# A change to a kernel

A Trainium2 kernel in Tile. Each change is traced through the code before it is run; then its result is given, and at the end why.

## The inputs

From the reference program:

~~~python
D_MODEL = 1024
BATCH = 1
SEQ = 512
DEPTH = 1
D_MIX = D_MODEL
ATTN_WIDTH = D_MIX // 2
HEAD_DIM = 64
N_HEADS = ATTN_WIDTH // HEAD_DIM
CONV_WIDTH = D_MIX - ATTN_WIDTH
CONV_GROUPS = CONV_WIDTH // HEAD_DIM
CONV_K = 31
D_IN = 3 * ATTN_WIDTH + N_HEADS + 2 * CONV_WIDTH
D_FF = int(math.ceil((8 * D_MODEL / 3) / 256) * 256)
Q_BLOCK = 128
N_MOD = 6
EPS = 1e-6
DEPTH_2 = 2
N_A_LAYERS = DEPTH_2 // 2
N_B_LAYERS = DEPTH_2 - N_A_LAYERS
M_EXPAND = 2
M_D_INNER = M_EXPAND * D_MODEL
M_HEADDIM = 64
M_HEADS = M_D_INNER // M_HEADDIM
M_GROUPS = 4
M_D_STATE = 128
M_D_CONV = 4
M_CHUNK = 128
M_CONV_DIM = M_D_INNER + 2 * M_GROUPS * M_D_STATE
M_IN_DIM = 2 * M_D_INNER + 2 * M_GROUPS * M_D_STATE + M_HEADS
SB_HEAD_DIM = 64
SB_HEADS = D_MODEL // SB_HEAD_DIM
SB_WIDTH = SB_HEADS * SB_HEAD_DIM
SB_BLOCK = 128
_drawn_inputs = setup_inputs
def setup_inputs(seed=0):
    out = dict(first_inputs(seed))
    for name, value in second_inputs(seed + 1).items():
        if name != "x":
            out[name + "_2"] = value
    return out
def setup_inputs(seed=0):
    import zlib
    import numpy as np
    out = dict(_drawn_inputs(seed))
    spreads = {}
    factors = {'conv_b': 8.0,
     'conv_ln_g': 3.706,
     'conv_ln_b': 8.0,
     'mix_pre_g': 2.847,
     'mix_post_g': 3.576,
     'ffn_pre_g': 2.721,
     'ffn_post_g': 4.053,
     'ada_b': 3.491,
     'ada_b_2': 4.789,
     'norm_g_2': 2.669,
     'm_conv_b_2': 8.0,
     'm_d_2': 11.914,
     'm_norm_g_2': 4.145,
     'kv_ada_b_2': 8.0,
     'kv_norm_g_2': 8.0}
    for name, (base, spread) in spreads.items():
        noise = np.random.default_rng([zlib.crc32(name.encode()), seed]).standard_normal(out[name].shape)
        drawn = base * np.exp(spread * noise) if base else spread * noise
        out[name] = __import__('jax').numpy.asarray(drawn.astype(out[name].dtype))
    for name, factor in factors.items():
        out[name] = (out[name] * factor).astype(out[name].dtype)
    return out
~~~

## The kernel

This version passes the check below. Parts that the changes do not touch are left out, as marked.

~~~python
from contextlib import ExitStack
from itertools import zip_longest
import concourse.bass as bass
import concourse.tile as tile
from concourse import mybir
from concourse._compat import with_exitstack
F32 = mybir.dt.float32
F32R = mybir.dt.float32r
I32 = mybir.dt.int32
BF16 = mybir.dt.bfloat16
AF = mybir.ActivationFunctionType
ALU = mybir.AluOpType
AX = mybir.AxisListType
P = 128
S = 512
D = 1024
NT = S // P
KD = D // P
EPS = 1e-6
# ... lines 20 to 25 stand in the diff
    def __init__(self, w, k0, nk, c0, nc, big=False):
        self.src = w[k0 * P : (k0 + nk) * P, c0 : c0 + nc].rearrange("(k p) c -> p k c", p=P)
        self.nk, self.nc, self.big = nk, nc, big
        self.parts = None
# ... lines 30 to 36 stand in the diff
        self.nk, self.nc = nk, nc
class Out:
    def __init__(self, b, w, ktiles, acts, big=()):
        self.b, self.acts, self.ktiles = b, acts, ktiles
        self.units = [b.add(Unit(w, k, 1, 0, D, big=i in big)) for i, k in enumerate(ktiles)]
# ... lines 42 to 44 left out
    def split(self, p):
        nc = self.b.nc
        sp = self.sp[p] = self.b.big(F32R)
        for i in (0, 1):
            a = self.acts(self.ktiles[2 * p + i])
            nc.scalar.copy(sp[:, i, :], a)
            nc.vector.tensor_tensor(sp[:, 2 + i, :], a, sp[:, i, :].bitcast(F32), ALU.subtract)
    def steps(self, ts, ks, ahead=()):
        ahead = list(ahead)
        def step(t, hf, i):
            b = self.b
            if t not in self.pss:
                self.pss[t] = [b.psum("pa" if t < 2 else "ps") for _ in range(2)]
            if i // 2 not in self.sp:
                self.split(i // 2)
            wh, wl = b.take(self.units[i])
            if ahead and ahead[0] not in self.sp:
                self.split(ahead.pop(0))
            sp, j = self.sp[i // 2], i % 2
            tb, cs = slice(t * P, (t + 1) * P), slice(hf * 512, hf * 512 + 512)
            b.mm3(self.pss[t][hf], sp[:, j, tb], sp[:, 2 + j, tb], wh[:, 0, cs], wl[:, 0, cs], i == 0, i == self.n - 1)
            if t == NT - 1 and hf == 1:
                b.drop(self.units[i])
        return [lambda t=t, hf=hf, i=i: step(t, hf, i) for t in ts for hf in (0, 1) for i in ks]
    def rest(self, i0):
        steps = []
        for i in range(i0, self.n - 2, 2):
            steps += self.steps(range(NT), (i, i + 1), (i // 2 + 1,))
        return steps
class Body:
    def __init__(self, ctx, tc, A, out):
# ... lines 76 to 78 left out
        self.rawp = pool("rawp", NRAW)
        self.whip = pool("whip", NRING)
        self.wlop = pool("wlop", NRING)
        self.bp = pool("bp", 2)
# ... lines 83 to 85 left out
        self.junkp = pool("junkp", 1)
        self.ps = pool("ps", 4, space=bass.MemoryType.PSUM)
        self.uid = 0
        self.lo_n = 0
        self.lo_pool = (1, 2)
# ... lines 91 to 96 stand in the diff
            e = str(i.engine)
            if e in prev:
                self.tc.add_manual_dep(i, prev[e].name, mybir.DependencyInfo(
                    mybir.DependencyClass.NoSync, mybir.DependencyReason.DATA), reason="order")
            prev[e] = i
    def run(self, *lists):
        order = [((i + 0.5) / len(l), n, f) for n, l in enumerate(lists) for i, f in enumerate(l)]
        for _, _, f in sorted(order, key=lambda o: o[:2]):
            f()
            self.pump()
# ... lines 107 to 109 left out
    def psum(self, tag="ps"):
        return self.ps.tile([P, 512], F32, tag=tag, name=self.nm(tag))
    def w512(self, dt=F32):
        return self.wk.tile([P, 512], dt, tag="w512", name=self.nm("w"))
    def big(self, dt=F32):
        return self.lp.tile([P, 4, 512], dt, tag="big", name=self.nm("b"))
# ... lines 116 to 118 left out
    def add(self, u):
        self.plan.append(u)
        if isinstance(u, Unit):
            n = self.rate
            self.plan += self.sums[:n]
            self.sums = self.sums[n:]
        return u
    def load(self, upto=None):
        while self.nload < (len(self.plan) if upto is None else upto) and self.nraw < NRAW:
            u = self.plan[self.nload]
            t = self.rawp.tile([P, 1024], F32, tag="raw", name=self.nm("raw"))
            u.raw = t[:, : u.nk * u.nc]
            self.nc.sync.dma_start(u.raw.rearrange("p (k c) -> p k c", k=u.nk), u.src)
            self.nload += 1
            self.nraw += 1
    def split(self, u):
        nc = self.nc
        n = u.nk * u.nc
        if u.big:
            b = self.big(F32R).rearrange("p a b -> p (a b)")
# ... lines 139 to 143 left out
        nc.scalar.copy(hi[:, :n], u.raw)
# ... lines 145 to 148 left out
        r = lambda t: t[:, :n].rearrange("p (k c) -> p k c", k=u.nk)
        u.parts = r(hi), r(lo)
    def advance(self):
        if self.nsplit == len(self.plan):
            return False
# ... lines 154 to 159 stand in the diff
        if isinstance(u, Sums):
            u.f(u.raw)
        else:
# ... lines 163 to 173 stand in the diff
        assert self.plan[self.nsplit] is u, "the plan's order"
        self.load()
        self.nsplit += 1
        return u.raw.rearrange("p (k c) -> p k c", k=u.nk)
    def drop_raw(self):
        self.nraw -= 1
    def drop(self, *us):
        self.ring -= sum(not u.big for u in us)
    def mm3(self, ps, lh, ll, rh, rl, first, last):
        mm = self.nc.tensor.matmul
        mm(ps, lhsT=lh, rhs=rh, start=first, stop=False)
        mm(ps, lhsT=lh, rhs=rl, start=False, stop=False)
        mm(ps, lhsT=ll, rhs=rh, start=False, stop=last)
    def proj_f(self, w, c0, ncol, act, evac):
        steps = []
        for u0 in range(0, ncol, 256):
            un = min(256, ncol - u0)
            kk = 4 if un > 128 else KD
            units = [self.add(Unit(w, k0, kk, c0 + u0, un)) for k0 in range(0, KD, kk)]
            for j0 in range(0, un, P):
                box = []
                def step(k, j0=j0, m=min(P, un - j0), kk=kk, un=un, u0=u0, units=units, box=box):
                    if k == 0:
                        box.append(self.psum("pa"))
                    wh, wl = self.take(units[k // kk])
                    a = act()
                    self.mm3(box[0][:m, :], wh[:, k % kk, j0 : j0 + m], wl[:, k % kk, j0 : j0 + m],
                             a[0][k // 4][:, k % 4, :], a[1][k // 4][:, k % 4, :], k == 0, k == KD - 1)
                    if j0 + m == un and k % kk == kk - 1:
                        self.drop(units[k // kk])
                    if k == KD - 1:
                        evac((u0 + j0) // P, box[0])
                steps += [lambda k=k, f=step: f(k) for k in range(KD)]
        return steps
    def proj_t(self, w, c0, act, evac, first=False):
        units = [self.add(Unit(w, k0, 2, c0, 512, big=first and k0 < 4)) for k0 in range(0, KD, 2)]
        pss = {}
        def step(t, k):
            if k == 0:
                pss[t] = self.psum("pa")
            a = act()
            wh, wl = self.take(units[k // 2])
            tb = slice(t * P, (t + 1) * P)
            self.mm3(pss[t], a[0][k // 4][:, k % 4, tb], a[1][k // 4][:, k % 4, tb], wh[:, k % 2, :], wl[:, k % 2, :],
                     k == 0, k == KD - 1)
            if t == NT - 1 and k % 2 == 1:
                self.drop(units[k // 2])
            if k == KD - 1:
                evac(t, pss[t])
        if first:
            return [[lambda t=t, k=k: step(t, k) for k in range(KD)] for t in range(NT)]
        return [lambda t=t, k=k + i: step(t, k) for k in range(0, KD, 2) for t in range(NT) for i in (0, 1)]
    def consts(self):
# ... lines 227 to 234 left out
        self.ones = t([P, P], F32, "ones")
# ... lines 236 to 254 left out
        nc.gpsimd.affine_select(out=self.U, in_=self.ones, pattern=[[1, P]], base=0, channel_multiplier=-1,
# ... lines 256 to 264 left out
    def rows_to_cols(self, rows, name):
# ... lines 266 to 273 left out
        def f():
            ps = self.psum()
# ... lines 276 to 278 left out
    def bcast_row(self, row):
        t = self.bp.tile([P, D], F32, tag="bc", name=self.nm("bc"))
        self.nc.sync.dma_start(t, row.partition_broadcast(P))
        return t
    def ada_sums(self, w, c0, c, fin):
        nc = self.nc
        box = {}
# ... lines 286 to 291 stand in the diff
                    nc.vector.tensor_scalar(acc, raw, ck, None, ALU.mult)
# ... lines 293 to 299 stand in the diff
        nc = self.nc
        def fin(acc):
            ps = self.psum()
            for j in range(KD):
                nc.tensor.matmul(ps[:, j : j + 1], lhsT=acc[:, j * P : (j + 1) * P], rhs=self.ones[:, 0:1],
                                 start=True, stop=True)
            g = self.cp.tile([P, KD], F32, name=name, tag=name)
            b = self.v[bias]
            if gain is None:
                nc.vector.tensor_tensor(g, ps[:, :KD], b, ALU.add)
            else:
# ... lines 311 to 338 stand in the diff
        box = {}
        def step(hf, k0, u):
            hs = slice(hf * 512, hf * 512 + 512)
            def f():
                if hf == 0 and k0 == 0:
                    box["G"] = self.bcast_row(grow)
                if k0 == 0:
                    box["ps"] = self.psum("pa")
                    box["b"] = self.w512()
                    nc.sync.dma_start(box["b"][0:1, :], brow[:, hs])
                raw = self.take_raw(u)
                ps = box["ps"]
                for k in (0, 1):
                    nc.tensor.matmul(ps, lhsT=c[:, k0 + k : k0 + k + 1].to_broadcast([P, P]), rhs=raw[:, k, :],
                                     start=k0 + k == 0, stop=False)
                self.drop_raw()
                if k0 == KD - 2:
                    nc.tensor.matmul(ps, lhsT=self.ones[0:1, :], rhs=box["b"][0:1, :], start=False, stop=True)
                    g = box["G"][:, hs]
                    nc.vector.tensor_tensor(g, ps, g, ALU.mult)
                    self.mods[name] = box["G"]
            return f
        return [[step(hf, k0, self.add(Raw(w, k0, 2, c0 + hf * 512, 512))) for k0 in range(0, KD, 2)]
                for hf in (0, 1)]
# ... lines 363 to 365 left out
    def rstd2(self, a, b, y):
        nc = self.nc
        e, m, q, r, u = (self.small() for _ in range(5))
        return [
            lambda: nc.vector.tensor_scalar(e, a, EPS, None, ALU.add),
            lambda: nc.scalar.activation(q, b, AF.Sqrt, bias=e),
            lambda: nc.vector.tensor_scalar(m, b, e, 0.5, ALU.add, ALU.mult),
# ... lines 373 to 376 left out
    def rsqrt(self, m, new):
# ... lines 378 to 380 left out
        nc.vector.tensor_scalar(y.bitcast(I32), i.bitcast(I32), -1, 0x5F3759DF, ALU.mult, ALU.add)
# ... lines 382 to 389 left out
    def block(self, t, pss, gate, norm, mod=None, h=None, keep=None):
# ... lines 391 to 393 left out
        hs = [slice(0, 512), slice(512, 1024)]
# ... lines 395 to 430 left out
        def f():
            G, Sh = (self.mods[n] for n in mod)
# ... lines 433 to 449 left out
    def boundary(self, out, gate, norm, mod, h, first, keep=None):
# ... lines 451 to 468 left out
    def log1p_exp(self, x, n):
# ... lines 470 to 479 left out
        for d in (15.0, 13.0, 11.0, 9.0, 7.0, 5.0, 3.0):
            nc.vector.scalar_tensor_tensor(p, p, 1.0 / d, q, ALU.add, ALU.mult)
        nc.vector.scalar_tensor_tensor(p, p, 1.0, s, ALU.add, ALU.mult)
        nc.vector.tensor_scalar(p, p, 2.0, None, ALU.mult)
        return p
    def stack(self, hi, lo, src, r, scale=None):
        nc = self.nc
        if scale is None:
            nc.scalar.copy(hi, src[r : r + 64, :])
# ... lines 489 to 492 left out
    def stack_q(self, qs, src, e):
        h, l = slice(64 * e, 64 * e + 64), slice(64 - 64 * e, 128 - 64 * e)
        self.stack(qs[h, :], qs[l, :], src, 64 * e, 0.125)
    def stack_k(self, ks, kx, src, e):
        nc = self.nc
        h, l = slice(64 * e, 64 * e + 64), slice(64 - 64 * e, 128 - 64 * e)
        self.stack(ks[h, :], ks[l, :], src, 64 * e)
        nc.scalar.copy(kx[l, :], src[64 * e : 64 * e + 64, :])
        nc.vector.tensor_copy(kx[h, :], ks[l, :].bitcast(F32))
    def qk(self, ps, qs, ks, kx, t, mask, extra=None):
        nc = self.nc
        N = (t + 1) * P
        tb = slice(t * P, N)
        nc.tensor.matmul(ps[:, :N], lhsT=qs[:, tb], rhs=ks[:, :N], start=True, stop=False)
        nc.tensor.matmul(ps[:, tb], lhsT=self.identb, rhs=mask, start=False, stop=False)
        if extra is not None:
            nc.tensor.matmul(ps[:, :N], lhsT=extra[0], rhs=extra[1][:, :N], start=False, stop=False)
        nc.tensor.matmul(ps[:, :N], lhsT=qs[:, tb], rhs=kx[:, :N], start=False, stop=True)
# ... lines 511 to 513 left out
    def pv(self, Ps, v, c0, done, scale=None, tag="pa"):
        nc = self.nc
        box, pts = {}, {}
        def mms(t, e):
            po = box["po"]
            for s in range(t + 1):
                c = c0 + 64 * e
                nc.tensor.matmul(po[:, t * P + 64 * e : t * P + 64 * e + 64], lhsT=pts[t, e][:, s * P : (s + 1) * P],
                                 rhs=v[:, s, c : c + 64], start=s == 0, stop=s == t)
        def trans(t, e):
            if t == 0 and e == 0:
                box["po"] = self.psum(tag)
            N = (t + 1) * P
            ps = self.psum()
            p = Ps()[e][t]
# ... lines 529 to 535 stand in the diff
            if scale is None:
                nc.scalar.copy(o, po)
            else:
                nc.vector.tensor_tensor(o.rearrange("p (a d) -> p a d", d=64), po.rearrange("p (a d) -> p a d", d=64),
                                        scale().unsqueeze(2).to_broadcast([P, 8, 64]), ALU.mult)
        def back():
            o = box["o"]
            ps = self.psum()
            for t in range(NT):
                nc.tensor.transpose(ps[:, t * P : (t + 1) * P], o[:, t * P : (t + 1) * P], self.ident)
# ... lines 546 to 557 stand in the diff
        nc, A = self.nc, self.A
        w = A["w_in"][0]
        act = lambda: self.h
        h = self.h = self.new_h()
        got = {}
        keep = lambda n: lambda j, ps: got.__setitem__(n, ps)
        cu = []
        for k in range(KD):
            u = Unit(w, k, 1, 0, D)
            u.src = w[k * P : (k + 1) * P, 1544:2568].rearrange("(k p) (b c) -> p (k b) c", p=P, b=2)[:, :, 0:384]
            u.nk, u.nc = 2, 384
            cu.append(self.add(u))
        self.sums = (self.ada_cols(A["ada_w"][0], 4 * D, self.c1, "bG2", "gG2", "G2")
# ... lines 571 to 580 stand in the diff
                X.append(self.big(F32R))
                if not Y:
                    Y.append(self.big(F32R))
                for e in (0, 1):
                    self.stack_q(X[-1][:, e, :], ps, e)
            def ek(j, ps, i=i):
                for e in (0, 1):
                    self.stack_k(X[-1][:, 2 + e, :], Y[0][:, 2 * (i % 2) + e, :], ps, e)
            Q.append((self.proj_f(w, i * P, P, act, eq), self.proj_f(w, 512 + i * P, P, act, ek)))
        g1 = self.ada_pe(A["ada_w"][0], 2 * D, A["ada_b"][:, 2 * D : 3 * D], A["mix_post_g"], self.c1, "g1")
        y, at = [], []
        out = Out(self, A["w_o"][0], [4, 5, 6, 7, 0, 1, 2, 3],
                  lambda k: at[0][:, k, :] if k < 4 else y[0][:, k - 4, :])
        assert not self.sums
        yield
        taps, ptaps = [], []
        y.append(self.big())
        us = self.big()
        yc = y[0]
        def conv(ct, val, gate):
            sg = self.w512()
            nc.scalar.activation(sg, gate, AF.Sigmoid)
            u = us[:, ct, :]
            nc.vector.tensor_tensor(u, val, sg, ALU.mult)
            def tap(d):
                wc = self.conv_w[:, (30 - d) * 4 + ct : (30 - d) * 4 + ct + 1]
                acc = yc[:, ct, d:]
# ... lines 608 to 614 stand in the diff
                        nc.scalar.mul(p, u[:, : S - d], wc)
                        nc.gpsimd.tensor_tensor(acc, acc, p, ALU.add)
                return f
            tap(0)()
            return [tap(d) for d in range(1, 31)]
        def some(l, n):
            r, l[:n] = l[:n], []
            return r
        self.startup()
        acc = [self.psum("pa" if j < 4 else "ps") for j in range(6)]
        self.lo_pool = (1, 1)
        self.first_h(0)
        for k in range(KD):
# ... lines 628 to 630 left out
            for ct in range(3):
                if ct == 1 and side:
                    self.first_cols(k + 1, side)
                for b in range(2):
                    cs = slice(ct * P, ct * P + P)
                    self.mm3(acc[2 * ct + b], wh[:, b, cs], wl[:, b, cs], h[0][k // 4][:, k % 4, :],
                             h[1][k // 4][:, k % 4, :], k == 0, k == KD - 1)
            if k + 2 < KD:
                self.pump()
            if k == 4:
# ... lines 641 to 652 stand in the diff
        hl = self.w512(F32R)
        nc.gpsimd.memset(hl.bitcast(F32), 0.0)
        lf = self.small_f = self.w512()[:, :32]
        def f1():
            ps = self.psum()
# ... lines 658 to 661 left out
        def f2():
            ps = self.psum()
            for c in range(NT):
                for b in range(c + 1):
                    nc.tensor.matmul(ps[:8, c * P : (c + 1) * P], lhsT=lf[:, 8 * b : 8 * b + 8],
                                     rhs=self.U if b == c else self.ones, start=b == 0, stop=b == c)
            nc.scalar.mul(hl[0:8, :], ps[:8, :], -1.0)
            nc.vector.scalar_tensor_tensor(hl[32:40, :], ps[:8, :], -1.0, hl[0:8, :].bitcast(F32),
# ... lines 670 to 676 stand in the diff
        pr = {}
        def scores(i):
            pr[i] = Ps, rs, ri = self.probs(), self.small(8), self.small(8)
            def step(t, e):
                N = (t + 1) * P
                hh = 2 * i + e
                ps = self.psum()
                self.qk(ps, X[i][:, e, :], X[i][:, 2 + e, :], Y[0][:, 2 * (i % 2) + e, :], t, self.mask_le,
                        (self.E[:, hh : hh + 1].to_broadcast([P, P]), hl))
                nm = self.small()
                nc.vector.reduce_max(nm, ps[:, :N], AX.X, negate=True)
                nc.scalar.activation(Ps[e][t], ps[:, :N], AF.Exp, bias=nm,
                                     accum_out=rs[:, 2 * t + e : 2 * t + e + 1])
                if t == NT - 1 and e == 1:
                    nc.vector.reciprocal(ri, rs)
            return [lambda t=t, e=e: step(t, e) for t in range(NT) for e in (0, 1)]
        def attend(i, tag="pa"):
# ... lines 694 to 704 stand in the diff
            for ct in range(4):
                nc.tensor.matmul(mu, lhsT=self.ones, rhs=yc[:, ct, :], start=ct == 0, stop=ct == 3)
            for ct in range(4):
                nc.vector.scalar_tensor_tensor(yc[:, ct, :], mu, -1.0 / 512.0, yc[:, ct, :], ALU.mult, ALU.add)
        def square(ct):
            sq = self.w512()
            nc.scalar.activation(sq, yc[:, ct, :], AF.Square)
            if ct == 0:
                box["var"] = self.psum()
            nc.tensor.matmul(box["var"], lhsT=self.ones, rhs=sq, start=ct == 0, stop=ct == 3)
        def factor():
            m = self.w512()
            nc.vector.tensor_scalar(m, box["var"], 1.0 / 512.0, EPS, ALU.mult, ALU.add)
            box["r"] = self.rsqrt(m, self.w512)
        def scale(ct):
            nc.vector.tensor_tensor(yc[:, ct, :], yc[:, ct, :], box["r"], ALU.mult)
            nc.scalar.activation(yc[:, ct, :], yc[:, ct, :], AF.Silu, scale=self.v_ln_g[:, ct : ct + 1],
# ... lines 722 to 729 stand in the diff
        self.lo_pool = (1, 2)
        self.boundary(out, lambda: self.mods["g1"], True, ("G2", "S2"), act, self.first["ffn"])
    def ffn(self):
        nc, A = self.nc, self.A
# ... lines 734 to 741 left out
        def eut(t, ps):
            nc.vector.tensor_tensor(gt[t], ps, gt[t], ALU.mult)
            pt = self.psum()
            for j in range(4):
                nc.tensor.transpose(pt[:, j * P : (j + 1) * P], gt[t][:, j * P : (j + 1) * P], self.ident)
            nc.scalar.copy(g[0][:, :, t * P : (t + 1) * P], pt.rearrange("p (j c) -> p j c", j=4))
        self.first["ffn"] = self.proj_t(w, 0, act, egt, first=True)
        self.sums = (self.ada_row(A["ada_w"][0], 5 * D, A["ada_b"][:, 5 * D : 6 * D], A["ffn_post_g"], self.c1, "g2")
                     + self.ada_cols(a2[0], D, self.c2, "bGm", "gGm", "Gm")
                     + self.ada_cols(a2[0], 0, self.c2, "bSm", None, "Sm")
                     + self.ada_cols(kw, D, self.c2, "bGk", "gGk", "Gk")
                     + self.ada_cols(kw, 0, self.c2, "bSk", None, "Sk"))
        ut = self.proj_t(w, F, act, eut)
        main = []
        for u0 in range(512, F, 256):
# ... lines 757 to 760 left out
            def eu(j, ps, gs=gs, u0=u0):
                i = u0 // P + j
                if i // 4 == len(g):
                    g.append(self.big())
                nc.vector.tensor_tensor(g[i // 4][:, i % 4, :], ps, gs[j], ALU.mult)
            main += self.proj_f(w, u0, 256, act, eg) + self.proj_f(w, F + u0, 256, act, eu)
        out = Out(self, A["w_ffn_out"][0], list(range(F // P)), lambda k: g[k // 4][:, k % 4, :])
        assert not self.sums
        yield
        g.append(self.big())
        self.run(ut)
        self.run(main)
        self.run(out.rest(0))
        self.h = self.new_h()
        self.boundary(out, lambda: self.mods["g2"], True, ("Gm", "Sm"), act, self.first["mamba"])
    def mamba(self):
# ... lines 777 to 781 left out
        got, z, xsT, BC, yT = {}, {}, {}, [], []
# ... lines 783 to 789 left out
        def conv(idx, dst):
            def f(j, ps):
                i = idx + j
                cv = self.w512()
                nc.scalar.activation(cv, ps, AF.Identity, scale=mw()[:, 72 + i : 73 + i], bias=mb()[:, i : i + 1])
                for d in (1, 2, 3):
                    m = (3 - d) * 24 + i
                    nc.vector.scalar_tensor_tensor(cv[:, d:], ps[:, : S - d], mw()[:, m : m + 1], cv[:, d:],
                                                   ALU.mult, ALU.add)
                nc.scalar.activation(dst(j), cv, AF.Silu)
            return f
# ... lines 801 to 816 left out
        main = [pxbc(0)]
# ... lines 818 to 868 left out
        def ssd(g):
            box = {}
            B, C = lambda: BC[0][:, 2 * (g % 2), :], lambda: BC[0][:, 2 * (g % 2) + 1, :]
            hs = slice(8 * g, 8 * g + 8)
            q = lambda n, c: hb(QT[:, n, 32 * c + 8 * g : 32 * c + 8 * g + 8])
            cs_ = [slice(c * P, (c + 1) * P) for c in range(NT)]
            def scores():
                ps = self.psum()
                for cs in cs_:
                    nc.tensor.matmul(ps[:, cs], lhsT=B()[:, cs], rhs=C()[:, cs], start=True, stop=True)
                box["sc"] = self.w512()
                nc.scalar.copy(box["sc"], ps)
# ... lines 881 to 936 left out
            def gate(c):
# ... lines 938 to 950 left out
            def trans(c):
# ... lines 952 to 955 left out
                nc.scalar.copy(yT[g][:, :, cs_[c]], ps.rearrange("p (j c) -> p j c", j=4))
            L = lambda f, *a: lambda: f(*a)
            s = [scores, bt, L(xs, 0), L(state, 0)]
# ... lines 959 to 967 left out
            e = [L(gate, c) for c in range(NT)] + [factor, L(norm, 0)]
# ... lines 969 to 971 left out
        for g in range(3):
            s, e = ssd(g)
            self.run(main[g + 1], s + e)
        s, e = ssd(3)
        self.run(main[4], s)
        self.run(out.steps((0, 1), range(4), (0, 1)), e)
        self.run(out.steps((2, 3), range(4), (2,)))
        self.run(out.rest(4))
        self.h = self.new_h()
        self.xnT = [self.big(), self.big()]
        self.boundary(out, lambda: self.mods["gm"], False, ("Gk", "Sk"), act, self.first["sb"], lambda: self.xnT)
    def sb(self):
# ... lines 984 to 986 left out
        vs, ks, ots, X, Y, zt = [], [], [], [], [], {}
        def ev(hf):
            def f(t, ps):
                if t == 0:
                    vs.append(self.big())
                nc.scalar.copy(vs[hf][:, t, :], ps)
            return f
        def ek(j, ps):
            if j % 4 == 0:
                ks.append(self.big())
            nc.scalar.copy(ks[j // 4][:, j % 4, :], ps)
        self.first["sb"] = self.proj_t(kw, 1024, act, ev(0), first=True)
        self.sums = self.ada_row(A["ada_w_2"][1], 2 * D, A["ada_b_2"][1:2, 2 * D :], None, self.c2, "gs")
        pv1 = self.proj_t(kw, 1024 + 512, act, ev(1))
        pk = self.proj_f(kw, 0, D, act, ek)
# ... lines 1002 to 1015 stand in the diff
            Q.append((self.proj_f(qw, i * P, P, act, eq), self.proj_f(qw, D + i * P, P, act, ez)))
        out = Out(self, A["sb_out_w_2"][0], list(range(8)), lambda k: ots[k // 4][:, k % 4, :], big=(4, 5, 6, 7))
        assert not self.sums
        yield
        self.run(pv1)
        h4 = [[None, None], [None, None]]
        def mod(k):
            if k % 4 == 0:
                for i in (0, 1):
                    h4[i][k // 4] = self.big(F32R)
            g, s = self.mods["Gs"][:, k : k + 1], self.mods["Ss"][:, k : k + 1]
            y = self.w512()
            nc.scalar.activation(y, self.xnT[k // 4][:, k % 4, :], AF.Identity, scale=g, bias=s)
# ... lines 1029 to 1035 left out
        def scores(i):
            Ps = pr[i] = self.probs()
            def step(t, e):
                N = (t + 1) * P
                ps = self.psum()
                self.qk(ps, X[i][:, e, :], X[i][:, 2 + e, :], Y[0][:, 2 * (i % 2) + e, :], t, self.mask_lt)
                pr_, R = Ps[e][t], self.w512()
                nc.scalar.activation(R[:, :N], ps[:, :N], AF.Sigmoid, scale=-1.0)
                nc.scalar.activation(pr_, ps[:, :N], AF.Sigmoid)
                nc.vector.tensor_tensor_scan(R[:, 0:N][:, ::-1], R[:, 0:N][:, ::-1], R[:, 0:N][:, ::-1], 1.0,
                                             ALU.mult, ALU.bypass)
                nc.gpsimd.tensor_tensor(pr_[:, : N - 1], pr_[:, : N - 1], R[:, 1:N], ALU.mult)
            return [lambda t=t, e=e: step(t, e) for t in range(NT) for e in (0, 1)]
        def attend(i, tag="pa"):
            def done(ps):
                if i % 4 == 0:
# ... lines 1052 to 1060 stand in the diff
        self.run(out.steps((0, 1), (4, 5)), attend(7, "ps"))
        gate = self.mods["gs"]
        fg = self.bcast_row(A["final_g_2"].unsqueeze(0))
        nc.scalar.activation(self.small(), self.ones[:, 0:1], AF.Sqrt, scale=0.0)
        def end(t):
            st = self.block(t, lambda: out.pss[t], lambda: gate, False)
# ... lines 1067 to 1071 left out
            for i in range(2):
                cs = slice(i * 512, i * 512 + 512)
# ... lines 1074 to 1076 left out
        self.run(out.steps((0,), (6, 7)))
        end(0)
        self.run(out.steps((1,), (6, 7)))
        end(1)
        self.run(out.steps((2,), range(8)))
        end(2)
        self.run(out.steps((3,), range(8)))
        end(3)
    def startup(self):
# ... lines 1086 to 1091 left out
        nc.scalar.dma_start(st[8:24, 0:P], rows(ab[:, 0 : 2 * D]))
# ... lines 1093 to 1096 left out
        def ada_raw(k):
            v = self.big().rearrange("p a (k c) -> p (a k) c", c=256)
            for b in (0, 1):
                nc.sync.dma_start(v[:, :, b * P : (b + 1) * P],
                                  aw[:, b * D + k * P : b * D + k * P + P].rearrange("(k p) c -> p k c", p=P))
# ... lines 1102 to 1107 left out
        ps = self.psum()
# ... lines 1109 to 1128 left out
        ps = self.psum()
# ... lines 1130 to 1132 left out
        nc.tensor.matmul(ps, lhsT=self.ones, rhs=dg, start=True, stop=True)
        nc.scalar.copy(R, ps)
        def first_sums(k):
# ... lines 1136 to 1138 left out
            acc = self.w512()[:, :256]
# ... lines 1140 to 1170 left out
        steps = []
# ... lines 1172 to 1231 left out
~~~

## The check

Each version is built for the chip and then run in the instruction-level simulator with its race detector on. The run must end, and the outputs must be finite and agree with the reference within bounds. A version can fail by a data race, a semaphore race, a deadlock, NaN or inf, wrong values, a read of memory that it has not written, or a refusal by the build. The simulator fills memory that was never written with NaN and refuses most reads of bytes that still belong to an earlier tile. Tile gives a tile its slot at its first write; tiles of one tag take their slots in the order in which the code first writes them, while other ready work may be reordered; a deadlock over slots is found when the kernel is built.

## Change 1, to the kernel above

~~~diff
--- before.py
+++ after.py
@@ -20,6 +20,7 @@
 NEG = -1.0e30
 NRAW = 3
 NRING = 4
+LAG = 3
 BOUNDARY = ("m0 a0 b0 c0 m1 a1 m2 n0 e0 c1 a2 r0 f0 m3 n1 e1 c2 a3 p0x r1 f1 p0y n2 e2 c3 r2 f2 p1 "
             "n3 e3 r3 f3 p2 p3")
 class Unit:
@@ -30,7 +31,7 @@
 class Sums:
     def __init__(self, w, k, c0, f):
         self.src = w[k * P : (k + 1) * P, c0 : c0 + D].rearrange("(k p) c -> p k c", p=P)
-        self.nk, self.nc, self.f = 1, D, f
+        self.nk, self.nc, self.f, self.k = 1, D, f, k
 class Raw:
     def __init__(self, w, k0, nk, c0, nc):
         self.src = w[k0 * P : (k0 + nk) * P, c0 : c0 + nc].rearrange("(k p) c -> p k c", p=P)
@@ -91,6 +92,8 @@
         self.plan, self.sums, self.rate = [], [], 1
         self.nload = self.nsplit = self.nraw = self.ring = 0
         self.mods = {}
+        self.delayed = []
+        self.summing = False
     def pin(self):
         prev = {}
         for i in list(self.nc.cur_bb.bb.instructions):
@@ -154,6 +157,8 @@
         u = self.plan[self.nsplit]
         if isinstance(u, Raw) or (isinstance(u, Unit) and not u.big and self.ring == NRING):
             return False
+        if isinstance(u, Sums) and u.k == 0 and self.summing:
+            return False
         self.load()
         self.nsplit += 1
         self.nraw -= 1
@@ -163,11 +168,20 @@
             self.split(u)
         return True
     def pump(self):
+        for d in list(self.delayed):
+            d[0] -= 1
+            if d[0] == 0:
+                self.delayed.remove(d)
+                d[1]()
         if self.advance():
             self.load()
+    def after(self, n, f):
+        self.delayed.append([n, f])
     def take(self, u):
         while u.parts is None:
-            assert self.advance(), "the plan's order"
+            if not self.advance():
+                assert self.delayed, "the plan's order"
+                self.delayed.pop(0)[1]()
         self.load()
         return u.parts
     def take_raw(self, u):
@@ -286,6 +300,7 @@
         def step(k):
             def f(raw):
                 if k == 0:
+                    self.summing = True
                     box["a"] = self.bp.tile([P, D], F32, tag="bc", name=self.nm("acc"))
                 acc, ck = box["a"], c[:, k : k + 1]
                 if k == 0:
@@ -293,7 +308,7 @@
                 else:
                     nc.vector.scalar_tensor_tensor(acc, raw, ck, acc, ALU.mult, ALU.add)
                 if k == KD - 1:
-                    fin(acc)
+                    self.after(16, lambda: fin(acc))
             return f
         return [Sums(w, k, c0, step(k)) for k in range(KD)]
     def ada_cols(self, w, c0, c, bias, gain, name):
@@ -311,28 +326,35 @@
                 nc.vector.scalar_tensor_tensor(g, ps[:, :KD], 1.0, b, ALU.add, ALU.add)
                 nc.vector.tensor_tensor(g, g, self.v[gain], ALU.mult)
             self.mods[name] = g
+            self.summing = False
         return self.ada_sums(w, c0, c, fin)
     def ada_row(self, w, c0, brow, grow, c, name):
         nc = self.nc
         def fin(acc):
             b = [self.w512() for _ in range(2)]
-            for hf in range(2):
-                hs = slice(hf * 512, hf * 512 + 512)
-                nc.sync.dma_start(b[hf][0:1, :], brow[:, hs])
-                nc.vector.tensor_tensor(acc[0:1, hs], acc[0:1, hs], b[hf][0:1, :], ALU.add)
             if grow is not None:
                 G = self.bcast_row(grow)
             else:
                 G = self.bp.tile([P, D], F32, tag="bc", name=self.nm("pl"))
             for hf in range(2):
-                g = G[:, hf * 512 : hf * 512 + 512]
-                ps = self.psum()
-                nc.tensor.matmul(ps, lhsT=self.ones, rhs=acc[:, hf * 512 : hf * 512 + 512], start=True, stop=True)
-                if grow is not None:
-                    nc.vector.tensor_tensor(g, ps, g, ALU.mult)
-                else:
-                    nc.scalar.copy(g, ps)
-            self.mods[name] = G
+                nc.sync.dma_start(b[hf][0:1, :], brow[:, hf * 512 : hf * 512 + 512])
+            def bias():
+                for hf in range(2):
+                    hs = slice(hf * 512, hf * 512 + 512)
+                    nc.vector.tensor_tensor(acc[0:1, hs], acc[0:1, hs], b[hf][0:1, :], ALU.add)
+            def row():
+                for hf in range(2):
+                    g = G[:, hf * 512 : hf * 512 + 512]
+                    ps = self.psum()
+                    nc.tensor.matmul(ps, lhsT=self.ones, rhs=acc[:, hf * 512 : hf * 512 + 512], start=True, stop=True)
+                    if grow is not None:
+                        nc.vector.tensor_tensor(g, ps, g, ALU.mult)
+                    else:
+                        nc.scalar.copy(g, ps)
+                self.mods[name] = G
+                self.summing = False
+            self.after(8, bias)
+            self.after(16, row)
         return self.ada_sums(w, c0, c, fin)
     def ada_pe(self, w, c0, brow, grow, c, name):
         nc = self.nc
@@ -529,7 +551,7 @@
             for s in range(t + 1):
                 nc.tensor.transpose(ps[:, s * P : (s + 1) * P], p[:, s * P : (s + 1) * P], self.ident)
             pts[t, e] = self.w512()
-            nc.scalar.copy(pts[t, e][:, :N], ps[:, :N])
+            (nc.scalar.copy, nc.vector.tensor_copy)[e](pts[t, e][:, :N], ps[:, :N])
         def out():
             o = box["o"] = self.w512()
             po = box["po"]
@@ -546,12 +568,12 @@
             done(ps)
         order = [(t, e) for t in range(NT) for e in (0, 1)]
         steps = []
-        for i in range(10):
+        for i in range(8 + LAG):
             def f(i=i):
                 if i < 8:
                     trans(*order[i])
-                if i >= 2:
-                    mms(*order[i - 2])
+                if i >= LAG:
+                    mms(*order[i - LAG])
             steps.append(f)
         return steps + [out, back]
     def fox(self):
@@ -571,10 +593,10 @@
                      + self.ada_cols(A["ada_w"][0], 3 * D, self.c1, "bS2", None, "S2"))
         c3 = [self.proj_f(w, c0 + 3 * P, P, act, keep(n)) for n, c0 in (("val", 1544), ("gate", 2056))]
         v = []
+        pv = self.proj_t(w, 1024, act, lambda t, ps: nc.scalar.copy(v[0][:, t, :], ps))
         self.rate = 2
-        pv = self.proj_t(w, 1024, act, lambda t, ps: nc.scalar.copy(v[0][:, t, :], ps))
+        pf = self.proj_f(w, 1536, 8, act, keep("f"))
         self.rate = 1
-        pf = self.proj_f(w, 1536, 8, act, keep("f"))
         X, Y, Q = [], [], []
         for i in range(4):
             def eq(j, ps):
@@ -608,7 +630,7 @@
                 def f():
                     if d == 0:
                         nc.scalar.activation(acc, u, AF.Identity, scale=wc, bias=self.v_conv_b[:, ct : ct + 1])
-                    elif ct < 3:
+                    elif ct < 2:
                         nc.vector.scalar_tensor_tensor(acc, u[:, : S - d], wc, acc, ALU.mult, ALU.add)
                     else:
                         p = self.w512()[:, : S - d]
@@ -641,12 +663,14 @@
                 self.later()
         self.rest()
         tp = [conv(ct, acc[2 * ct], acc[2 * ct + 1]) for ct in range(3)]
-        taps += [t for z in zip(*tp) for t in z]
-        self.run(c3[0] + c3[1], some(taps, 12))
-        ptaps += conv(3, got["val"], got["gate"])
+        taps += [t for z in zip(*tp[:2]) for t in z]
+        ptaps += tp[2]
+        self.run(c3[0] + c3[1], some(taps, 10), some(ptaps, 5))
+        tp = conv(3, got["val"], got["gate"])
+        ptaps[:] = [t for z in zip_longest(ptaps, tp) for t in z if t]
         self.lo_pool = (1, 2)
         v.append(self.big())
-        self.run(pv, some(taps, 18), some(ptaps, 8))
+        self.run(pv, some(taps, 20), some(ptaps, 14))
         self.run(pf)
         f = self.w512()
         nc.scalar.activation(f[:8, :], got["f"][:8, :], AF.Identity, bias=self.b_f)
@@ -670,7 +694,7 @@
                                            ALU.mult, ALU.subtract)
         self.run(Q[0][0][:4])
         f1()
-        self.run(Q[0][0][4:] + Q[0][1][:4], some(taps, 5))
+        self.run(Q[0][0][4:] + Q[0][1][:4], some(taps, 5), some(ptaps, 4))
         f2()
         self.run(Q[0][1][4:], some(taps, 3), some(ptaps, 2))
         at.append(self.big())
@@ -694,11 +718,6 @@
             return self.pv(lambda: pr[i][0], v[0], i * P,
                            lambda ps: nc.scalar.copy(at[0][:, i, :], ps), lambda: pr[i][2], tag)
         main = [q for i in range(1, 4) for q in Q[i]] + g1
-        for i in range(4):
-            self.run(main[2 * i], attend(i - 1) if i else [], some(taps, 8), some(ptaps, 3))
-            self.run(main[2 * i + 1], scores(i), some(taps, 5), some(ptaps, 3))
-        for t in taps + ptaps:
-            t()
         box = {}
         def mean():
             mu = self.psum()
@@ -722,8 +741,16 @@
                                  bias=self.v_ln_b[:, ct : ct + 1])
         ln = [mean] + [lambda ct=ct: square(ct) for ct in range(4)] + [factor]
         ln += [lambda ct=ct: scale(ct) for ct in range(4)]
-        self.run(attend(3, "ps"), ln)
-        self.run(out.steps((0, 1), range(4), (0, 1)))
+        idle = [lambda: None]
+        for i in range(3):
+            n = (2, 5, 4)[i]
+            self.run(main[2 * i], attend(i - 1) if i else [], some(taps, n), some(ptaps, 6))
+            self.run(main[2 * i + 1], scores(i) + idle, some(taps, n), some(ptaps, 6))
+        for t in taps + ptaps:
+            t()
+        self.run(main[6], attend(2), ln[:5])
+        self.run(main[7], scores(3) + idle, ln[5:])
+        self.run(out.steps((0, 1), range(4), (0, 1)), attend(3, "ps"))
         self.run(out.steps((2, 3), range(4), (2,)))
         self.run(out.rest(4))
         self.h = self.new_h()
@@ -1002,14 +1029,9 @@
         Q = []
         for i in range(8):
             def eq(j, ps, i=i):
-                X.append(self.big(F32R))
-                if not Y:
-                    Y.append(self.big(F32R))
                 for e in (0, 1):
                     self.stack_q(X[i][:, e, :], ps, e)
             def ez(j, ps, i=i):
-                for e in (0, 1):
-                    self.stack_k(X[i][:, 2 + e, :], Y[0][:, 2 * (i % 2) + e, :], ks[i // 4][:, i % 4, :], e)
                 zt[i] = self.w512()
                 nc.scalar.activation(zt[i], ps, AF.Sigmoid)
                 nc.vector.tensor_tensor(zt[i], ps, zt[i], ALU.mult)
@@ -1052,9 +1074,17 @@
                     ots.append(self.big())
                 nc.vector.tensor_tensor(ots[i // 4][:, i % 4, :], ps, zt[i], ALU.mult)
             return self.pv(lambda: pr[i], vs[i // 4], i % 4 * P, done, None, tag)
-        self.run(Q[0][0] + Q[0][1])
+        def keys(i):
+            def step(e):
+                if e == 0:
+                    X.append(self.big(F32R))
+                    if not Y:
+                        Y.append(self.big(F32R))
+                self.stack_k(X[i][:, 2 + e, :], Y[0][:, 2 * (i % 2) + e, :], ks[i // 4][:, i % 4, :], e)
+            return [lambda: step(0), lambda: step(1)]
+        self.run(Q[0][0] + Q[0][1], keys(0))
         for i in range(7):
-            self.run(Q[i + 1][0], attend(i - 1) if i else [])
+            self.run(Q[i + 1][0], attend(i - 1) if i else [], keys(i + 1))
             self.run(Q[i + 1][1], scores(i))
         self.run(out.steps((0, 1), (0, 1)), attend(6))
         self.run(out.steps((0, 1), (2, 3)), scores(7))
~~~

### Trace

1. The diff, hunk by hunk.
 - `LAG = 3`; `Sums` stores `k`; `Body` gains `delayed` and `summing`.
 - `advance` refuses a `Sums` with `k == 0` while `summing`; `pump` counts down delayed calls; `take` can force them.
 - `ada_sums` delays `fin` by 16 pumps; `ada_row` splits into DMA, `bias` (8) and `row` (16): tags "bc", "w512", "ps".
 - `pv`: `e == 1` copies go to VectorE, and `mms` lags by 3 (tag "w512").
 - `fox`: rates move; conv group 2 goes to GpSimd; tap counts change; `ln` and `attend(3,"ps")` move.
 - `sb`: X, Y and `stack_k` move from `eq`/`ez` into `keys` (tag "big").

2. Do the fox sums still run out? There are 16. The two c3 units take 2, the four `pv` units at rate 1 take 4, the `pf` unit at rate 2 takes 2, and the eight Q units take 8. The total is 16, so `assert not self.sums` holds. The stretch of the plan with these sums ends `Q3q, T6, Q3k, T7`, and `R0` is next.

3. Can `take_raw` meet a blocked head? It asserts `self.plan[self.nsplit] is u`. Just before R0 stands T7, whose k is 7, so the new refusal does not apply. Q3k is taken in the first step of `main[5]`, and over a dozen pumps follow in that run, so T7 is consumed before `main[6]`.

4. Can `take` stall behind a blocked group? For Q0k the head is T0. `advance()` returns False, `self.delayed.pop(0)[1]()` runs the G2 `fin`, `summing` becomes False, and the loop goes on. For an `ada_row`, the first pop runs `fin`, which appends `bias` and then `row`; the next pops run them in that order, and `row` clears the flag. When pumped, they come 8 and 16 later, in the same order.

5. "bc" has two slots. Can three tiles be live? A new `acc` is taken only at k == 0, which waits for the earlier group's `fin` or `row`. In fox, at R0, the live tiles are the S2 `acc` and g1's `G`. In `ffn`, g2's `acc` sits beside g1's `G`; eight sums later, past the boundary, the new `G` takes g1's slot. In `sb`, gs and `fg` are two.

6. A delayed `fin` calls `self.psum()`. Can it land while `Out` holds all four "ps" banks? In fox T7 is consumed in `main[5]`, and `main[6]` brings 4 + 13 + 5 = 22 pumps, above 16, before `out.steps((2,3)...)`. In `ffn`, 40 sums meet 4 + 36 units, so the last sum follows the last main unit. A ring of 4 holds the current pair and the next: the last unit is split about a projection ahead, and 16 steps per projection repay a stall of 16 pumps. Its `fin` falls before `out.rest(0)`. The mamba plan is left out; nothing printed puts a sum that late.

7. Does the longer lag break `out.steps((0, 1), (0, 1)), attend(6)`, where four "pa" tiles of `pss` meet `po`? The out list has 8 steps, and `pss[1][1]` is first written at index 6, position 6.5/8 = 0.8125. `attend` now has 13 steps: its last `mms` is index 10, 10.5/13 = 0.8077, and `out` is index 11, 0.885. Before, these were 0.792 and 0.875. So the PE has every product into `po` queued before it waits for the fifth slot, and the ScalarE copy that frees `po` needs no later matmul. The margin is 0.005, yet the order stands.

8. Are "w512" tiles exhausted? `pts` has four live instead of three. In `main[6]` there are also `hl`, `box["b"]`, `sq` and `o`: eight beside those of `probs()`, against seven before with `p` for `sq`. In `sb` there are two `zt`, four `pts` and `o`: seven beside those of `probs()`. The pool's size is in lines left out, so this cannot be formed into a fault. `b` in `ada_row` is held for 8 pumps and is then read by `bias`, which needs nothing later.

9. Conv. Group 2's taps use `nc.scalar.mul(p, u...)` and then `nc.gpsimd.tensor_tensor(acc, acc, p)`, all in SBUF; the Trainium skill's PSUM page bars GpSimd from PSUM only, and `u` was already evacuated. Taps: 10 + 20 + 5 + 3 + 4 + 10 + 8 = 60 of 60. Ptaps: 5 + 14 + 4 + 2 + 36 = 61, covering 60. `zip_longest` keeps each group's order and drops None. The leftover loop runs before `ln[:5]`, so `mean` reads finished rows.

10. Reordered fox tail. `ln[5:]` ends in the run of `main[7]`. The following `out.steps((0, 1), range(4), (0, 1))` uses ktiles 4 to 7, which are `y`, so `at` is not needed while `attend(3)` runs beside it. The first split of `at` is `(2,)` in the next run. `out` holds four "pa" banks, and `attend(3,"ps")` uses `po` and transposes in "ps". `var` holds one "ps" bank from `square(0)` to `factor`, leaving three for the one-at-a-time scores. `scores(3)` sets `pr[3]` before `attend(3)`.

11. `keys` in `sb`: is X[i] there before `eq` writes? With 16 steps, `keys(0)` falls at 0.25 and 0.75 and `eq` at 7.5/16 = 0.469. Later, `eq` falls at 0.9375 of an 8-step list, after both keys. `scores(i)` comes in a later run, so all q and k slices are written. `keys(i+1)` writes Y slices last read by `scores(i-1)`, an earlier run, and Tile orders that. X[i+1] takes a slot when X[i-1] is already dead; the peak of h4 4, vs 2, ks 2, X 2, Y 1, ots 1 = 12 is unchanged.

12. The VectorE copy in `pv` reads one PSUM tensor and writes fp32 SBUF, which that page allows; Tile orders its bank against the transposes.

13. Weighing: no certain fault was met. The riskiest access is the fifth "pa" tile beside `po` in `attend(6)`, closed by `mms` ending at 0.8077 before 0.8125. What remains is slot pressure in "w512" and the unprinted mamba plan. The forecast is a pass.

Verdict before the run: it passes the check (chance of passing: 77 in 100).

### Result

The version passed the check.

## Why change 1 passed

A near version deadlocked:

~~~text
DeadlockException: Deadlock detected!
Tile acc_664_3124 (needed by I-3125, InstTensorScalarPtr from kernel.py::301) is waiting for a slot of tag 'bc' of pool 'bp' (bufs=2); all of that tag's slots are held by acc_552_2601, bc_660_3108.
Tile raw_665_3126 (needed by I-3127, InstDMACopy from kernel.py::133) is waiting for a slot of tag 'raw' of pool 'rawp' (bufs=3); all of that tag's slots are held by raw_653_3064, raw_655_3071, raw_663_3119.
If the tiles on a line above must be live at the same time, raise bufs= for their tag or give some of them another tag.
  line 1242, in kernel: with tile.TileContext(nc) as tc:
~~~

From that version to this one (the hunks that bear on the fault; 10 others are left out):

~~~diff
--- before.py
+++ after.py
@@ -32,5 +32,5 @@
     def __init__(self, w, k, c0, f):
         self.src = w[k * P : (k + 1) * P, c0 : c0 + D].rearrange("(k p) c -> p k c", p=P)
-        self.nk, self.nc, self.f = 1, D, f
+        self.nk, self.nc, self.f, self.k = 1, D, f, k
 class Raw:
     def __init__(self, w, k0, nk, c0, nc):
@@ -94,4 +94,5 @@
         self.mods = {}
         self.delayed = []
+        self.summing = False
     def pin(self):
         prev = {}
@@ -157,4 +158,6 @@
         if isinstance(u, Raw) or (isinstance(u, Unit) and not u.big and self.ring == NRING):
             return False
+        if isinstance(u, Sums) and u.k == 0 and self.summing:
+            return False
         self.load()
         self.nsplit += 1
@@ -177,5 +180,7 @@
     def take(self, u):
         while u.parts is None:
-            assert self.advance(), "the plan's order"
+            if not self.advance():
+                assert self.delayed, "the plan's order"
+                self.delayed.pop(0)[1]()
         self.load()
         return u.parts
@@ -296,4 +301,5 @@
             def f(raw):
                 if k == 0:
+                    self.summing = True
                     box["a"] = self.bp.tile([P, D], F32, tag="bc", name=self.nm("acc"))
                 acc, ck = box["a"], c[:, k : k + 1]
@@ -321,4 +327,5 @@
                 nc.vector.tensor_tensor(g, g, self.v[gain], ALU.mult)
             self.mods[name] = g
+            self.summing = False
         return self.ada_sums(w, c0, c, fin)
     def ada_row(self, w, c0, brow, grow, c, name):
@@ -346,4 +353,5 @@
                         nc.scalar.copy(g, ps)
                 self.mods[name] = G
+                self.summing = False
             self.after(8, bias)
             self.after(16, row)
~~~

The "bc" pool has two slots (`pool("bp", 2)`), and the delayed `fin` and `row` make an accumulator outlive its last sum. What keeps it right is `if isinstance(u, Sums) and u.k == 0 and self.summing: return False`: the next group's first sum, which first writes a new `acc`, is refused until `fin` or `row` sets `self.summing = False`. `take` then runs `self.delayed.pop(0)[1]()`, so the refusal cannot stop the plan.

The near version lacks those lines. Its message shows `acc_664_3124` waiting while `acc_552_2601` and `bc_660_3108` hold both slots. Most likely these are the g2 accumulator and the `G` that `fin` of `ada_row` has fetched, still awaiting `bias` and `row`, with Gm's first sum already written ahead of them. `row`, which frees the old accumulator, then stands later in the order than the blocked write. The full raw slots, a second line of the message, likely follow, since the blocked sum is what would consume raw data. The old kernel ran `fin(acc)` at once at the last sum, so no delayed reader existed there. The rule, that all slots of a tag held by live tiles block the next tile, comes from the message.

On a chip. No chip run of this version is shown, and a pass in the simulator leaves that open.

The trace in hindsight. The forecast was right. Step 5 decided it: "which waits for the earlier group's `fin` or `row`" is the protection the near version lacks, although step 13 ranked `attend(6)` as riskiest.

Step 4 is false where, for Q0k, it has the pop run the G2 `fin`. `pf`, S6 and S7 enter once the first `pv` unit is dropped, about a quarter through a run of 32 + 20 + 14 = 66 pumps; the 16 pumps end within that run, so T0 is no longer refused.

Step 6 is false in "a stall of 16 pumps": for g2 it is 16 + 16 = 32, through `fin` and then `row`. It is also false in "In fox T7 is consumed in `main[5]`": with a ring of 4, Q3k is split when Q1k is dropped at the end of `main[1]`, and T7 follows at the next pump. The S2 `fin` therefore runs during `main[2]`, so step 5 is false in holding the S2 `acc` live at R0; both conclusions stand with more room.

The pass settles step 8's doubt over "w512" and step 6's over mamba, both resting on left-out lines.

To carry over. When the last use of a pooled accumulator is deferred, check what stops the next tile of its tag from being written before that use, and that a refused item can still be forced forward.
